# A change to a kernel

A Trainium2 kernel in raw Bass. Each change is traced through the code before it is run; then its result is given, and at the end why.

## The inputs

From the reference program:

~~~python
D_MODEL = 1024
BATCH = 1
SEQ = 256
DEPTH = 2
D_SSD = D_MODEL
SSD_HEADDIM = 64
SSD_HEADS = D_SSD // SSD_HEADDIM
SSD_GROUPS = 4
HEADS_PER_GROUP = SSD_HEADS // SSD_GROUPS
SSD_STATE = 128
CHUNK = 128
CONV_WIDTH = 3
CONV_XBC = D_SSD + 2 * SSD_GROUPS * SSD_STATE
D_SC = D_MODEL
SC_GROUPS = 16
D_MIX = D_SSD + D_SC
D_FF = ((8 * D_MODEL // 3 + 255) // 256) * 256
RMS_EPS = 1e-5
DT_MIN = 1e-3
DT_MAX = 1e-1
IN_COLS = D_SSD + CONV_XBC + 2 * SSD_HEADS + 3 * D_SC
SPLIT_POINTS = (D_SSD,
                D_SSD + CONV_XBC,
                D_SSD + CONV_XBC + SSD_HEADS,
                D_SSD + CONV_XBC + 2 * SSD_HEADS,
                D_SSD + CONV_XBC + 2 * SSD_HEADS + D_SC,
                D_SSD + CONV_XBC + 2 * SSD_HEADS + 2 * D_SC)
_first_inputs = first_inputs
_narrow_inputs = first_inputs
CONV_CH = D_MODEL // 2
CONV_WIDTH_2 = 31
DIFF_QK_DIM = 64
DIFF_V_DIM = 2 * DIFF_QK_DIM
DIFF_HEADS = D_MODEL // 256
MOBA_HEAD_DIM = 64
MOBA_TOPK = 3
def setup_inputs(seed=0):
    out = dict(first_inputs(seed))
    for name, value in second_inputs(seed + 1).items():
        if name != "x":
            out[name + "_2"] = value
    return out
def setup_inputs(seed=0):
    import zlib
    import numpy as np
    out = dict(_drawn_inputs(seed))
    spreads = {}
    factors = {'b_gate_2': 8.0,
     'conv_b_2': 8.0,
     'conv_ln_g_2': 199.419,
     'conv_ln_b_2': 200.0,
     'lam_q1_2': 6.345,
     'lam_k1_2': 8.0,
     'lam_q2_2': 7.489,
     'lam_k2_2': 200.0,
     'diff_subln_g_2': 200.0,
     'b_ff1_2': 7.892,
     'b_ff2_2': 2.874}
    for name, (base, spread) in spreads.items():
        noise = np.random.default_rng([zlib.crc32(name.encode()), seed]).standard_normal(out[name].shape)
        drawn = base * np.exp(spread * noise) if base else spread * noise
        out[name] = __import__('jax').numpy.asarray(drawn.astype(out[name].dtype))
    for name, factor in factors.items():
        out[name] = (out[name] * factor).astype(out[name].dtype)
    return out
~~~

## The kernel

This version passes the check below. Parts that the changes do not touch are left out, as marked.

~~~python
import math
from contextlib import ExitStack
import numpy as np
import concourse.bass as bass
from concourse import mybir
SEQ = 256
D = 1024
P = 128
DEPTH = 2
TOK = SEQ // P
EPS = 1e-5
HEADS = 16
# ... lines 13 to 15 left out
FF_TILES = D_FF // P
FF_PAIRS = FF_TILES // 2
# ... lines 18 to 38 left out
P2 = {}
# ... lines 40 to 42 left out
    P2[_name] = _at
# ... lines 44 to 53 left out
def constants():
# ... lines 55 to 57 left out
    low = i[:, None] >= i[None, :]
# ... lines 59 to 79 left out
class Chain:
    def __init__(self, engine, sem):
        self.engine, self.sem, self.n = engine, sem, 0
# ... lines 83 to 86 left out
    def sync(self, n=None):
        if self.n:
            self.engine.wait_ge(self.sem, self.n if n is None else n)
    def restart(self):
        self.sync()
        self.engine.sem_clear(self.sem)
        self.n = 0
# ... lines 94 to 132 left out
C1 = C1_FFN + 3 * FF_PAIRS
# ... lines 134 to 138 left out
U2_OUT = 28
U2_WO = U2_OUT + 12
U2_FF = U2_WO + 4
U2 = U2_FF + FF2_PAIRS
N_ROW_DMAS = 6
N_FFN_ROW_DMAS = 3 + 4
# ... lines 145 to 150 stand in the diff
DT_CHUNK = 1
PAIR_SLOTS = [12, 14, 16, 18, 20, 22, 24, 26]
GROUP_END = {PAIR_SLOTS[2 * g + 1]: g for g in range(GROUPS)}
ROW_SLOTS = [c - 2 for c in PAIR_SLOTS]
CONV_OPS = {4: 7, 5: 4, 6: 4, 7: 4, 8: 4, 9: 9, 10: 8, 11: 4, 12: 4, 13: 4, 14: 2, 15: 2, 16: 2, 17: 2, 18: 4, 19: 8, 20: 8,
            21: 10, 22: 8, 23: 8, 24: 4, 25: 5}
# ... lines 157 to 159 left out
def build(nc, a, consts, out):
    f32, f32r, bf16, i32 = mybir.dt.float32, mybir.dt.float32r, mybir.dt.bfloat16, mybir.dt.int32
    ALU, ACT, AX = mybir.AluOpType, mybir.ActivationFunctionType, mybir.AxisListType
    ds = bass.ds
    with ExitStack() as ctx:
# ... lines 165 to 172 left out
        nh, nl = inputs[:, :, 0, :], inputs[:, :, 1, :]
# ... lines 174 to 180 left out
        pall2 = sb("params_second", [P, DEPTH, NP2])
        pc1 = sb("params_first_layer", [P, NP1])
        pc2 = sb("params_second_layer", [P, NP2])
        in_cols = sb("input_norm_columns", [P, DEPTH, 2, 8])
        in_col = sb("input_norm_layer", [P, 2, 8])
# ... lines 186 to 190 left out
        tmp = [sb(f"pair{i}", [P, 2, SEQ]) for i in range(5)]
        small = sb("small", [P, 64])
# ... lines 193 to 199 left out
        with ExitStack() as c0:
            prow = sb("param_rows", [P, 16, P], c=c0)
            prow2 = sb("param_rows_second", [P, 4, P], c=c0)
# ... lines 203 to 234 left out
        acc = [ctx.enter_context(nc.psum_tensor(f"bank{i}", [P, 512], f32)) for i in range(4)]
        ring_banks = ctx.enter_context(nc.psum_tensor("ring_banks", [P, 4, 512], f32))
        ring = [ring_banks[:, i, :] for i in range(4)]
        def wide_bank(u, m):
            return ring[2 * (u % 2) + m]
# ... lines 240 to 246 left out
        rows2_loaded, lam_loaded, skip_loaded, skip_ready = sem("rows2_loaded"), sem("lam_loaded"), sem("skip_loaded"), sem("skip_ready")
        rows2_zero, lam_exp, rstd_ready, var_ready, root_ready, half_ready, n_first = sem("rows2_zero"), sem("lam_exp"), sem("rstd_ready"), sem("var_ready"), sem("root_ready"), sem("minus_half_ready"), sem("first_tokens_scaled")
# ... lines 249 to 251 left out
        act_chain, dve_chain = sem("act_chain"), sem("dve_chain")
        zero_ready, pt_ready, p_ready = sem("zero_ready"), sem("params_transposed"), sem("params_ready")
        h_added, ss_ready, first_squares = sem("h_added"), sem("squares_summed"), sem("first_squares")
        n_scaled, n_turned, n_fp, n_hi, n_ready = sem("n_scaled"), sem("n_turned"), sem("n_fp"), sem("n_hi"), sem("n_ready")
        out_mid, out_ready = sem("first_tokens_done"), sem("out_ready")
        in_col_ready = sem("in_col_ready")
# ... lines 258 to 270 left out
        fc_ready, prod_ready, hid_hi, hid_ready, acc_done = sem("fc_ready"), sem("prod_ready"), sem("hid_hi"), sem("hid_ready"), sem("acc_done")
        act_read, lam_done = sem("act_read"), sem("lam_done")
# ... lines 273 to 313 left out
        ident = K("ident")
# ... lines 315 to 432 left out
        def _(pe):
# ... lines 434 to 436 left out
            def low(c, cx, half):
                pe.wait_ge(w_ready, (cx + c) * 2 + (2 * RAW + 1 + half))
# ... lines 439 to 646 left out
            def keep_clock(n, b):
                for _ in range(n):
                    mm(b[:, :], zt[:, 0:P], zt[:, :], start=True, stop=True, skip_group_check=True)
            def turn_params():
# ... lines 651 to 653 left out
                last.then_inc(pt_ready, 1)
            def turned(r, with_params=False):
# ... lines 656 to 664 left out
                for b in range(4):
                    pe.wait_ge(n_scaled, r * 3 + min(b + 1, 3))
                    turn(1, 2 * b)
                    turn(1, 2 * b + 1).then_inc(n_turned, 1)
            pe.sem_inc(chunk_done, SPL)
            pe.wait_ge(zero_ready, 2)
            keep_clock(22, ring[3])
            pe.wait_ge(ident_loaded, 16)
            for l in range(DEPTH):
# ... lines 674 to 678 left out
                if l == 0:
# ... lines 680 to 682 left out
                    last.then_inc(pt_ready, 1)
# ... lines 684 to 777 left out
                for q in range(4):
# ... lines 779 to 781 left out
                    gemm_out(25 + q, cx, ring[2 * half:2 * half + 2], 8 + 4 * (q // 2), q < 2, False)
                    slot(25 + q)
                for q in range(4):
                    half = q % 2
                    pe.wait_ge(mixssd_ready, l * 4 + 2 + 2 * (q // 2))
                    gemm_out(29 + q, cx, ring[2 * half:2 * half + 2], 4 * (q // 2), False, q >= 2, out_mid if q >= 2 else None)
                    if q < 2:
                        slot(29 + q)
                keep_clock(8, acc[3])
# ... lines 791 to 794 left out
                for j in range((FF_PAIRS - 1) // 2):
                    for i in range(2):
                        c, x = C1_FFN + 2 + 3 * i, cx + j * 6
                        v, y = U1_FFN + 2 + 2 * i, ux + j * 4
                        gemm_wide(c, x, y + v + 3, v)
# ... lines 800 to 814 stand in the diff
                    if p:
                        pe.wait_ge(smax, l * 16 + 2 * p)
                    pe.wait_ge(qk_ready, l * 8 + (4 if p < 4 else 8))
                    f, i = p // 4, p % 4
                    for t, (lo, hi) in enumerate(spans):
# ... lines 820 to 825 left out
                def flip(n, b=2):
# ... lines 827 to 830 left out
                    for i in range(3):
                        last = nc.tensor.transpose(acc[b][:, i * P:(i + 1) * P], src[:, i * P:(i + 1) * P], ident)
# ... lines 833 to 948 left out
        def _(pool):
            pool.memset(prow[:, 0:6, :], 0.0).then_inc(zero_ready, 1)
            pool.memset(zt[:], 0.0).then_inc(zero_ready, 1)
            pool.memset(minus_half, -0.5).then_inc(half_ready, 1)
            pool.memset(in_cols[:], 0.0).then_inc(zero_ready, 1)
            def roots(r):
                for t in range(TOK):
                    pool.wait_ge(var_ready, r * 2 + t + 1)
                    nc.gpsimd.tensor_tensor(norm_small[:, 3, t:t + 1], norm_small[:, 2, t:t + 1], minus_half[:, 0:1], ALU.pow).then_inc(root_ready, 1)
            def spread_roots(k, n):
                pool.wait_ge(spread_var, k + 1)
                nc.gpsimd.tensor_tensor(small[:, 24:24 + n], small[:, 16:16 + n], minus_half[:, 0:n], ALU.pow).then_inc(spread_root, 1)
# ... lines 961 to 985 left out
            pool.wait_ge(zero_ready, 3)
# ... lines 987 to 992 left out
            for k in range(4 * DEPTH):
                if k and k % 4 == 0:
                    roots(k // 2 - 1)
                    roots(k // 2)
                if k == 4 * DEPTH - 1:
                    pool.wait_ge(y_done, HEADS // 2 * DEPTH)
                    pool.memset(prow2[:], 0.0).then_inc(rows2_zero, 1)
                if k % 4 == 0:
                    soft_plus(k // 4)
                spread_roots(k, TOK)
            pool.memset(hpad[:, :, 0:TAPS - 1], 0.0).then_inc(zero_ready, 1)
# ... lines 1004 to 1016 stand in the diff
            chain(nc.gpsimd.tensor_tensor(lam, e[:, :, 0], e[:, :, 1], ALU.subtract))
# ... lines 1018 to 1023 stand in the diff
                spread_roots(4 * DEPTH + 2 * l + 1, TOK)
                for m in range(4):
                    pool.wait_ge(ring_free, l * U2 + (UB2 + U2_OUT + 4 + m + RING + 1))
                    if m % 2 == 0:
                        pool.wait_ge(chunk_done, l * C2 + (CB2 + 31 + m // 2 + SPL + 1))
                    x = macc[:, 2 * m:2 * m + 2, :]
                    product = tmp[(0, 1, 3, 4)[m]]
                    nc.gpsimd.tensor_tensor(x, x, product[:], ALU.add).then_inc(pool_added, 1)
                for i in range(2):
                    roots(2 * DEPTH + 1 + 2 * l + i)
        @block.scalar
        def _(act):
            chain = Chain(act, act_chain)
            A = nc.scalar.activation
            def split_hi(c, cx, cr, n=1024, halves=(0, 1)):
                s, t = c % RAW, c % SPL
                if halves == (0,):
# ... lines 1041 to 1044 left out
                for i in halves:
                    A(whi[:, t, i * n:(i + 1) * n], raw[:, s, i * n:(i + 1) * n], ACT.Copy).then_inc(hi_done, 1)
            def multiplied(c, cx):
                act.wait_ge(chunk_done, cx + (c + SPL + 1))
            def square_sum(t, half):
                A(unit(n_tok, t, half), unit(h, t, half), ACT.Square, accum_out=norm_small[:, half, t:t + 1]).then_inc(ss_ready, 1)
            def scale_first(r):
                act.wait_ge(rstd_ready, r - 2 * DEPTH)
                for half in range(2):
                    o, x, y = unit(n_tok, 0, half), unit(h, 0, half), norm_small[:, 3, 0:1]
                    A(o, x, ACT.Identity, bias=norm_small[:, 5, 0:1], scale=y).then_inc(n_first, 1)
            act.wait_ge(zero_ready, 1)
# ... lines 1057 to 1059 left out
            for i, d in enumerate("fb"):
                for q, name in enumerate((f"dt_bias_{d}", f"a_log_{d}")):
                    fetch(nc.scalar, prow[88 + q:89 + q, 2:6:3, 16 * i:16 * i + 16], a[name].unsqueeze(0), ffn_rows_loaded)
            split_hi(0, 0, 0, halves=(0,))
            act.wait_ge(p_ready, 4)
            a_exp = pall1[0:32, :, P1["a_exp"]]
            def input_hi(r, weight):
                for i, k in enumerate(TRANSPOSED):
                    if r == 0 and i == 4:
                        split_hi(0, 0, 0, halves=(1,))
                    act.wait_ge(n_turned, r * 4 + (k // 2 + 1))
                    if i >= 2:
                        act.wait_ge(n_ready, r * 8 + (i - 1))
# ... lines 1073 to 1088 stand in the diff
                act.wait_ge(pc_ready, l * 2 + 1)
                input_hi(l * 2, "norm1")
                split_hi(1, cx, cr, columns(list1, 1))
                if l == 0:
                    act.wait_ge(pt_ready, 2)
                    for q in range(DEPTH):
                        for i in range(2):
                            off, n = P1_LATE + 88 * i, 88 + 2 * i
                            chain(A(pall1[:, q, off:off + n], acc[3][:, (2 * q + i) * P:(2 * q + i) * P + n], ACT.Copy))
                    chain.sync()
                    chain(A(a_exp, a_exp, ACT.Exp))
# ... lines 1100 to 1102 left out
                A(pc1[:, P1_LATE:NP1], pall1[:, ds(l, 1), P1_LATE:NP1].rearrange("p a n -> p (a n)"), ACT.Copy).then_inc(pc_ready, 1)
                def half(b, m):
                    return b[:, m * SEQ:(m + 1) * SEQ]
# ... lines 1106 to 1116 left out
                def heads_exp(p, i):
                    chain.sync()
                    A(decay[:, i, :], decay[:, i, :], ACT.Exp, scale=-1.0).then_inc(exp_ready, 1)
# ... lines 1120 to 1122 left out
                def group_hi(g):
                    act.wait_ge(y3_ready, l * 4 + g + 1)
                    A(hidh[:, 2 * g:2 * g + 2, :], yb, ACT.Copy).then_inc(y_hi, 1)
# ... lines 1126 to 1128 left out
                def extras(c):
                    if c == 5:
                        act.wait_ge(dtT, l + 1)
                        A(dtok[:].rearrange("p a b -> p (a b)"), acc[0][:, 0:128], ACT.Copy).then_inc(dtok_ready, 1)
                    if c == 6:
                        act.wait_ge(cs_done, l + 1)
                        A(sums, acc[2][0:32, :].rearrange("p (d t) -> p d t", d=2), ACT.Copy).then_inc(sums_ready, 1)
                        A(diag[:, 2, :], acc[3][:, 0:128], ACT.Copy).then_inc(cs_ready, 1)
# ... lines 1137 to 1145 left out
                for c in range(9):
                    multiplied(c, cx)
                    if c == DT_CHUNK:
                        act.wait_ge(dt_dve, l * 2 + 1)
                        A(dts[:, 1, :], dts[:, 1, :], ACT.Exp).then_inc(dt_act, 1)
# ... lines 1151 to 1165 left out
                for q in range(4):
# ... lines 1167 to 1173 left out
                    A(tmp[4][:], pair(ring[u % RING]), ACT.Tanh, scale=0.5).then_inc(th_ready, 1)
# ... lines 1175 to 1177 left out
                for j in range(4):
                    c, u = 13 + 3 * j, 12 + 3 * j
                    multiplied(c, cx)
                    A(tmp[0][:], pair(ring[u % RING]), ACT.Copy).then_inc(sc_mid, 1)
# ... lines 1182 to 1195 left out
                    A(hidh[:, 8 + 2 * j:10 + 2 * j, :], tmp[3][:], ACT.Copy).then_inc(mixsc_hi, 1)
# ... lines 1197 to 1211 left out
                def ffn_pair(c, x, xr, u, y, gs, gx, closes=False):
                    n = l * (2 * FF_PAIRS - 1) + (gx + gs) * 2
                    f = fcol[:, gs % 2, :]
                    A(f.rearrange("p (a h t) -> p a h t", a=4, h=2), ffn_cols[:, :, :, ds(gx * 2 + 2 * gs, 2)], ACT.Copy).then_inc(fc_ready, 1)
                    act.wait_ge(fc_ready, l * FF_PAIRS + gx + (gs + 1))
# ... lines 1217 to 1222 left out
                    def tanh():
                        act.wait_ge(taps_done, n + 1)
                        A(tmp[4][:], tmp[0][:], ACT.Tanh, scale=0.5).then_inc(th_ready, 1)
                    multiplied(c, x)
                    A(tmp[2][:], wide_low(u), ACT.Copy).then_inc(low_copied, 1)
                    split_hi(c + 2, x, xr)
                    middle(0, lambda m: tmp[2][:, m, :])
                    if closes:
                        tanh()
                        multiplied(c + 1, x)
                        for m in range(2):
                            k = 2 + m
                            last = A(tmp[1][:, m, :], half(wide_bank(u + 1, 0), m), ACT.Identity, bias=f[:, 12 + k:13 + k], scale=f[:, 4 + k:5 + k])
                        last.then_inc(conv_mid, 1)
                        split_hi(c + 3, x, xr)
                    else:
                        multiplied(c + 1, x)
                        A(tmp[3][:], wide_low(u + 1), ACT.Copy).then_inc(low_copied, 1)
# ... lines 1241 to 1245 left out
                    act.wait_ge(prod_ready, l * FF_PAIRS + gx + (gs + 1))
                    t0 = 2 * (gs % 2)
                    A(hidh[:, t0:t0 + 2, :], tmp[1][:], ACT.Copy).then_inc(hid_hi, 1)
                ffn_pair(C1_FFN, cx, cr, U1_FFN, ux, 0, 0)
                for j in range((FF_PAIRS - 1) // 2):
                    for i in range(2):
                        x, xr, y = cx + j * 6, cr + j * 2, ux + j * 4
                        c = C1_FFN + 2 + 3 * i
                        closes = i == 1 and j == (FF_PAIRS - 1) // 2 - 1
# ... lines 1255 to 1281 stand in the diff
                act.wait_ge(p_ready, 5)
                act.sem_inc(waited, 1)
                A(pc2[:], pall2[:, ds(l, 1), :].rearrange("p a n -> p (a n)"), ACT.Copy).then_inc(pc_ready, 1)
                act.wait_ge(pc_ready, l + (2 * DEPTH + 1))
                def exps(p):
                    for r in range(2):
                        act.wait_ge(smax, l * 16 + 2 * p + r + 1)
                        e = probs[r] if p < 4 else block_probs(2 * p - 4 + r)
                        for t, (lo, hi) in enumerate(spans):
                            k = 2 * r + t
                            last = A(e[:, lo:hi], e[:, lo:hi], ACT.Exp, bias=small[:, k:k + 1], scale=-1.0, accum_out=small[:, 8 + k:9 + k])
                        last.then_inc(e_done, 1)
                def scaled(m):
                    act.wait_ge(block_scales, l * 4 + m + 1)
                    for r in range(2):
                        e = block_probs(4 + 2 * m + r)
                        for t, (lo, hi) in enumerate(spans):
                            last = A(e[:, lo:hi], e[:, lo:hi], ACT.Copy, scale=small[:, 12 + 2 * r + t:13 + 2 * r + t])
                        last.then_inc(p_done, 1)
                def copy_pt(n, b=2):
# ... lines 1302 to 1304 left out
                    A(pt[:, n % 2, :], acc[b][:, 0:384], ACT.Copy).then_inc(pt_copied, 1)
# ... lines 1306 to 1310 left out
                def moba_hi(i):
                    act.wait_ge(pv_done, l * 12 + 6 + 2 * i)
                    A(hidh[:, 4 + i, :], acc[3][:, 0:SEQ], ACT.Copy).then_inc(m_hi, 1)
# ... lines 1314 to 1336 left out
                for c in range(28):
                    kind, b = list2[c][0], ring[c % RING]
                    multiplied(c, cx)
                    if kind == "conv_a":
                        if c:
                            act.wait_ge(h_conv, l * 2 + 1)
                        A(tmp[2][:], pair(b), ACT.Copy).then_inc(act_read, 1)
                    elif kind == "conv_g":
                        A(tmp[3][:], pair(b), ACT.Tanh, scale=0.5).then_inc(act_read, 1)
                    elif kind == "qk":
# ... lines 1347 to 1349 left out
                        A(tmp[i % 2][:], pair(b), ACT.Copy).then_inc(act_read, 1)
                    elif kind == "v":
                        col = 256 * (c - 8) if c < 10 else 512 + 256 * (c - 14)
                        A(vtok[:, :, col:col + 256], b[:, :].rearrange("p (t n) -> p t n", t=2), ACT.Copy).then_inc(act_read, 1)
                    else:
                        k = 2 * (c - 16)
                        A(gates[:, k:k + 2, :], wide_low(c), ACT.Copy).then_inc(gate_low, 1)
                    split_hi(c + 2, cx, cr)
                    if c == 25:
                        for q in range(2):
                            act.wait_ge(o_turned, l * 2 + q + 1)
                            A(hidh[:, 2 * q:2 * q + 2, :], pair(acc[q]), ACT.Copy, scale=p2("subln")).then_inc(o_hi, 1)
# ... lines 1362 to 1368 left out
                for t in range(TOK):
                    A(conv_normed[:, t, :], acc[t][:, :], ACT.Identity, bias=conv_shift[:, t:t + 1], scale=small[:, 24 + t:25 + t]).then_inc(conv_scaled, 1)
# ... lines 1371 to 1379 left out
                for q in range(2):
                    act.wait_ge(cact, l * 2 + q + 1)
                    A(hidh[:, 8 + 2 * q:10 + 2 * q, :], cacc[:, 2 * q:2 * q + 2, :], ACT.Copy).then_inc(chi, 1)
                split_hi(32, cx, cr, columns(list2, 32))
                split_hi(33, cx, cr, columns(list2, 33))
                for q in range(4):
# ... lines 1386 to 1390 left out
                    A(hidh[:, 2 * q:2 * q + 2, :], macc[:, 2 * q:2 * q + 2, :], ACT.Copy, scale=0.5).then_inc(mp_hi, 1)
# ... lines 1392 to 1396 left out
                def ff_pair(c, x, xr, u, y, gs, gx):
                    multiplied(c, x)
                    for m in range(2):
                        k = gx * 2 + (P2["b_ff1"] + 2 * gs + m)
                        last = A(tmp[gs % 3][:, m, :], wide_low(u + gx)[:, m, :], ACT.Identity, bias=pc2[:, ds(k, 1)], scale=1.0)
# ... lines 1402 to 1405 left out
                    A(hidh[:, t0:t0 + 2, :], tmp[3][:], ACT.Copy).then_inc(hid_hi, 1)
                ff_pair(C2_FF, cx, cr, U2_FF, ux, 0, 0)
                for j in range((FF2_PAIRS - 1) // 3):
                    for i in range(3):
                        x, xr, y = cx + j * 6, cr + j * 2, ux + j * 3
                        c = C2_FF + 1 + 2 * i
                        ff_pair(c, x, xr, U2_FF + 1 + i, y, 1 + i, j * 3)
# ... lines 1413 to 1418 stand in the diff
                act.wait_ge(last_mean, t + 1)
                for half in range(2):
                    A(gates[:, 8 + 4 * t + 2 * half:10 + 4 * t + 2 * half, :].rearrange("p a t -> p (a t)"), unit(h, t, half), ACT.Square, bias=mean_var[:, t, 0:1],
                      accum_out=norm_small[:, half, t:t + 1]).then_inc(ss_ready, 1)
        @block.vector
        def _(dve):
            V = nc.vector
            chain = Chain(dve, dve_chain)
            stt, ts, tt = V.scalar_tensor_tensor, V.tensor_scalar, V.tensor_tensor
            MUL, ADD, SUB = ALU.mult, ALU.add, ALU.subtract
            def split_lo(c, cx, halves=(0, 1), n=1024):
                s, t = c % RAW, c % SPL
                for i in halves:
                    dve.wait_ge(hi_done, cx * 2 + (2 * c + i + 1))
                    r = slice(i * n, (i + 1) * n)
                    tt(wlo[:, t, r], raw[:, s, r], whi[:, t, r].bitcast(f32), SUB).then_inc(w_ready, 1)
            def split_quarter(c, cx, i):
                s, t = c % RAW, c % SPL
                dve.wait_ge(hi_done, cx * 2 + (2 * c + i // 2 + 1))
                r = slice(i * 512, i * 512 + 512)
                ins = tt(wlo[:, t, r], raw[:, s, r], whi[:, t, r].bitcast(f32), SUB)
                if i % 2:
                    ins.then_inc(w_ready, 1)
                else:
                    chain(ins)
            def multiplied(c, cx):
                dve.wait_ge(chunk_done, cx + (c + SPL + 1))
            def half(b, m):
                return b[:, m * SEQ:(m + 1) * SEQ]
# ... lines 1448 to 1451 left out
            def ask_roots(sums, n, scale):
                ts(small[:, 16:16 + n], sums, scale, EPS, MUL, ADD).then_inc(spread_var, 1)
# ... lines 1454 to 1462 left out
            def root(r, t, centred):
                v, y = norm_small[:, 2, t:t + 1], norm_small[:, 3, t:t + 1]
                if centred:
                    chain.sync()
                    n = chain(V.bn_aggr(mean_var[:, t, :], stats[:, t, :, :]))
                    yield
                    chain.sync(n)
                    ts(v, mean_var[:, t, 1:2], EPS, None, ADD).then_inc(var_ready, 1)
                else:
                    n = chain(ts(v, norm_small[:, 0, t:t + 1], 1.0 / D, EPS, MUL, ADD))
                    yield
                    chain.sync(n)
                    stt(out=v, in0=norm_small[:, 1, t:t + 1], scalar=1.0 / D, in1=v, op0=MUL, op1=ADD).then_inc(var_ready, 1)
                yield
                if t == 0 and centred:
                    dve.wait_ge(root_ready, r * 2 + 1)
                    stt(out=norm_small[:, 5, 0:1], in0=mean_var[:, 0, 0:1], scalar=-1.0, in1=y, op0=MUL, op1=MUL).then_inc(rstd_ready, 1)
                    yield
            def steps(first, n):
                for _ in range(n):
                    next(first, None)
            def second_tokens(r, first, centred, half_summed=None, summed=None):
# ... lines 1485 to 1487 left out
                if not centred:
                    dve.wait_ge(ss_ready, half_summed)
                    next(second)
                    dve.wait_ge(root_ready, r * 2 + 1)
                    for half_ in range(2):
                        ts(unit(n_tok, 0, half_), unit(h, 0, half_), norm_small[:, 3, 0:1], None, MUL).then_inc(n_first, 1)
                    dve.wait_ge(ss_ready, summed)
# ... lines 1495 to 1497 left out
                for lo, hi in ((0, 256), (256, 512), (512, 1024)):
                    o, x, y = n_tok[:, 1, lo:hi], h[:, 1, lo:hi], norm_small[:, 3, 1:2]
                    if centred:
                        ins = ts(o, x, mean_var[:, 1, 0:1], y, SUB, MUL)
                    else:
                        ins = ts(o, x, y, None, MUL)
                    ins.then_inc(n_scaled, 1)
            def input_lo(r, weight):
                for i, k in enumerate(TRANSPOSED):
                    if r == 0 and i == 4:
                        split_lo(0, 0, halves=(1,))
                    dve.wait_ge(n_hi, r * 8 + (i + 1))
                    stt(out=nl[:, k, :], in0=half(acc[k // 2], k % 2), scalar=p1(weight, k), in1=nh[:, k, :].bitcast(f32),
                        op0=MUL, op1=SUB).then_inc(n_ready, 1)
# ... lines 1512 to 1537 stand in the diff
            dve.sem_inc(ring_free, RING)
            def first_square(t, half_, done):
                x = unit(h, t, half_)
                V.tensor_tensor_reduce(out=unit(n_tok, t, half_), in0=x, in1=x, scale=1.0, scalar=0.0, op0=MUL, op1=ADD,
                                       accum_out=norm_small[:, half_, t:t + 1]).then_inc(done, 1)
            for half_ in range(2):
                dve.wait_ge(x_loaded[half_], 16)
                first_square(0, half_, first_squares)
            first = root(0, 0, False)
            dve.wait_ge(first_squares, 2)
            steps(first, 2)
            for half_ in range(2):
                dve.wait_ge(x_loaded[2 + half_], 16)
                first_square(1, half_, ss_ready)
            second = root(0, 1, False)
            dve.wait_ge(ss_ready, 2)
            steps(second, 2)
            dve.wait_ge(root_ready, 1)
            for half_ in range(2):
                ts(unit(n_tok, 0, half_), unit(h, 0, half_), norm_small[:, 3, 0:1], None, MUL).then_inc(n_first, 1)
            dve.wait_ge(root_ready, 2)
            for lo, hi in ((0, 256), (256, 512), (512, 1024)):
                ts(n_tok[:, 1, lo:hi], h[:, 1, lo:hi], norm_small[:, 3, 1:2], None, MUL).then_inc(n_scaled, 1)
            dve.wait_ge(pt_ready, 1)
            for l in range(DEPTH):
                ts(pall1[:, l, 0:64], ring[0][:, l * P:l * P + 64], 0.5, None, MUL).then_inc(p_ready, 1)
                V.tensor_copy(pall1[:, l, 64:P1_LATE], ring[0][:, l * P + 64:l * P + P1_LATE]).then_inc(p_ready, 1)
            split_lo(0, 0, halves=(0,))
            chain.restart()
            for l in range(DEPTH):
# ... lines 1568 to 1595 left out
                def group_gate(g):
# ... lines 1597 to 1603 left out
                    stt(out=yb, in0=yb, scalar=0.5, in1=zz[:, 2 * g:2 * g + 2, :], op0=MUL, op1=MUL).then_inc(y2_ready, 1)
# ... lines 1605 to 1615 left out
                def group_lo(g):
                    dve.wait_ge(y_hi, l * 4 + g + 1)
                    tt(hidl[:, 2 * g:2 * g + 2, :], yb, hidh[:, 2 * g:2 * g + 2, :].bitcast(f32), SUB).then_inc(mixssd_ready, 1)
# ... lines 1619 to 1644 left out
                for c in range(9):
                    multiplied(c, cx)
                    if c == DT_CHUNK:
# ... lines 1648 to 1650 left out
                        stt(out=u_, in0=x, scalar=-1.0, in1=x, op0=MUL, op1=ALU.min).then_inc(dt_dve, 1)
                        dve.wait_ge(dt_act, l * 2 + 1)
                        ts(w, u_, 1.0, None, ADD).then_inc(dt_dve, 1)
# ... lines 1654 to 1667 left out
                    stt(out=y, in0=tmp[4][:], scalar=1.0, in1=y, op0=ADD, op1=MUL).then_inc(xbc_ready, 1)
                    extras(c)
                for q in range(4):
# ... lines 1671 to 1674 left out
                    stt(out=zz[:, 2 * q:2 * q + 2, :], in0=tmp[4][:], scalar=1.0, in1=pair(ring[u % RING]), op0=ADD, op1=MUL).then_inc(ring_free, 1)
# ... lines 1676 to 1678 left out
                for j in range(4):
# ... lines 1680 to 1686 left out
                    tt(tmp[1][:], tmp[0][:], pair(ring[(u + 1) % RING]), MUL).then_inc(ring_free, 1)
# ... lines 1688 to 1696 left out
                    tt(tmp[3][:], tmp[2][:], pair(ring[(u + 2) % RING]), MUL).then_inc(pb_ready, 1)
# ... lines 1698 to 1702 left out
                    tt(hidl[:, 8 + 2 * j:10 + 2 * j, :], tmp[3][:], hidh[:, 8 + 2 * j:10 + 2 * j, :].bitcast(f32), SUB).then_inc(mixsc_ready, 1)
                    extras(c + 2)
                for c in range(25, 33):
                    if c >= 31:
                        half_ = c - 31
                        for t in range(TOK):
# ... lines 1709 to 1713 left out
                            tt(x, x, ring[2 * half_ + t][:, :], ADD).then_inc(ring_free, 1)
                            if c == 32 and t == 0:
                                first = root(l * 2 + 1, 0, False)
                                dve.wait_ge(ss_ready, l * 8 + 5)
# ... lines 1718 to 1725 left out
                def ffn_pair(c, x, u, y, gs, gx, closes=False):
                    f = fcol[:, gs % 2, :]
                    n = l * (2 * FF_PAIRS - 1) + (gx + gs) * 2
                    def parts_added(side):
                        b = tmp[2 + side]
                        dve.wait_ge(low_copied, n + side + 1)
                        tt(b[:], wide_high(u + side), b[:], ADD).then_inc(ring_free, 1)
                    def taps(side, b, read=taps_done):
                        dve.wait_ge(ring_free, y + (u + side + RING + (1 if read is taps_done else 0)))
# ... lines 1735 to 1755 left out
                    stt(out=tmp[1][:], in0=tmp[0][:], scalar=0.5, in1=tmp[1][:], op0=MUL, op1=MUL).then_inc(prod_ready, 1)
                    if closes:
                        split_lo(c + 3, x, halves=(0,))
                    elif gx + gs:
                        split_lo(c + 4, x)
                    dve.wait_ge(hid_hi, l * FF_PAIRS + gx + (gs + 1))
                    t0 = 2 * (gs % 2)
                    tt(hidl[:, t0:t0 + 2, :], tmp[1][:], hidh[:, t0:t0 + 2, :].bitcast(f32), SUB).then_inc(hid_ready, 1)
                    if closes:
                        split_lo(c + 3, x, halves=(1,))
                ffn_pair(C1_FFN, cx, U1_FFN, ux, 0, 0)
                chain.restart()
                for j in range((FF_PAIRS - 1) // 2):
                    for i in range(2):
                        x, y = cx + j * 6, ux + j * 4
                        c = C1_FFN + 2 + 3 * i
                        closes = i == 1 and j == (FF_PAIRS - 1) // 2 - 1
                        ffn_pair(c, x, U1_FFN + 2 + 2 * i, y, 1 + i, j * 2, closes)
                        if closes:
                            split_lo(c + 4, x)
                    chain.restart()
                for q in range(4):
                    t, half_ = q // 2, q % 2
# ... lines 1779 to 1790 stand in the diff
            dve.wait_ge(zero_ready, 5)
            for l in range(DEPTH):
                cx, ux = l * C2 + CB2, l * U2 + UB2
                dve.wait_ge(in_col_ready, l + 1)
                shifted_lo(l * 2 + 2 * DEPTH, lambda k: in_col[:, 0, k:k + 1], lambda k: in_col[:, 1, k:k + 1], (0, cx) if l else None)
                split_lo(1, cx)
# ... lines 1797 to 1799 left out
                def residual(t, half_):
                    x, cols = unit(h, t, half_), slice(512 * half_, 512 * half_ + 512)
                    n = chain(stt(out=x, in0=unit(n_tok, t, half_), scalar=ALPHA, in1=scale_rows[:, 0, cols], op0=MUL, op1=MUL))
                    chain.sync(n)
                    chain(stt(out=x, in0=scale_rows[:, 1, cols], scalar=ALPHA, in1=x, op0=MUL, op1=ADD))
# ... lines 1805 to 1853 left out
                def block_recip(m):
                    dve.wait_ge(e_done, l * 16 + 10 + 2 * m)
                    V.reciprocal(small[:, 12:16], small[:, 8:12]).then_inc(block_scales, 1)
# ... lines 1857 to 1874 left out
                def extras(c):
# ... lines 1876 to 1878 left out
                    if 2 <= m < 5 and not late or m == 4 and late:
                        k = m - 2 + late
                        dve.wait_ge(m_hi, l * 4 + k + 1)
                        tt(hidl[:, 4 + k, :], acc[3][:, 0:SEQ], hidh[:, 4 + k, :].bitcast(f32), SUB).then_inc(moba_ready, 1)
# ... lines 1883 to 1890 left out
                for c in range(28):
                    kind, b = list2[c][0], ring[c % RING]
                    if kind == "gate":
                        k = 2 * (c - 16)
                        dve.wait_ge(gate_low, l * 12 + c - 15)
                        tt(gates[:, k:k + 2, :], wide_high(c), gates[:, k:k + 2, :], ADD).then_inc(ring_free, 1)
# ... lines 1897 to 1903 left out
                    if kind == "conv_g":
                        j = c // 2
                        stt(out=hpad[:, 2 * j:2 * j + 2, TAPS - 1:], in0=tmp[3][:], scalar=1.0, in1=tmp[2][:], op0=ADD, op1=MUL).then_inc(h_conv, 1)
# ... lines 1907 to 1911 left out
                    if c == 25:
                        for q in range(2):
                            dve.wait_ge(o_hi, l * 2 + q + 1)
                            stt(out=hidl[:, 2 * q:2 * q + 2, :], in0=pair(acc[q]), scalar=p2("subln"), in1=hidh[:, 2 * q:2 * q + 2, :].bitcast(f32),
                                op0=MUL, op1=SUB).then_inc(diff_ready, 1)
# ... lines 1917 to 1939 left out
                def gate_product(c, m):
                    first = c < 30
# ... lines 1942 to 1992 left out
                for c in range(36, 40):
                    if c >= 38:
                        half_ = c - 38
                        for t in range(TOK):
# ... lines 1997 to 2006 left out
                            if c == 39 and t == 0:
                                first = root(l * 2 + (2 * DEPTH + 1), 0, True)
# ... lines 2009 to 2054 left out
                for q in range(4):
# ... lines 2056 to 2066 left out
                    if q == 1:
                        first = root(l * 2 + (2 * DEPTH + 2), 0, True)
# ... lines 2069 to 2127 left out
~~~

## The check

Each version is built for the chip and then run in the instruction-level simulator with its race detector on. The run must end, and the outputs must be finite and agree with the reference within bounds. A version can fail by a data race, a semaphore race, a deadlock, NaN or inf, wrong values, a read of memory that it has not written, or a refusal by the build. The simulator fills memory that was never written with NaN and refuses most reads of bytes that still belong to an earlier tile. The race detector takes semaphore waits and drains, with what follows from them, as order. Queue order serves between TensorE's matmuls and transposes, except in the row-tile case below; on another engine it does not order a compute instruction's write after an earlier compute instruction's read, whatever the distance. It also counts as data races, when nothing orders them, two engines on one PSUM bank and 32-partition quadrant, reads included; two matmuls from different row tiles of one tiling mode into one bank and quadrant; and two Pool instructions in which different Q7 cores both read or both write the same 16 partitions, the cores being counted from each operand's start partition. A wait on an engine's compute instruction covers its earlier compute instructions. Most reads of SBUF or PSUM bytes last written under another tensor's name are refused, padding included.

## Change 1, to the kernel above

~~~diff
--- before.py
+++ after.py
@@ -145,6 +145,7 @@
 N_SECOND_ROW_DMAS = 11 + 1 + 1
 P1_LATE = P1["ffn_w"]
 TRANSPOSED = (0, 2, 1, 3, 4, 6, 5, 7)
+BY_ACT = (3, 5, 7)
 RES_STEP, RES_COLS = 204, 208
 CB2 = DEPTH * C1
 UB2 = DEPTH * U1
@@ -800,15 +801,16 @@
                         if i == 1 and j == (FF_PAIRS - 1) // 2 - 1:
                             pe.wait_ge(ring_free, y + v + 4)
                             gemm(c + 1, x, None, y, [wide_bank(v + 1, 0)], 8, 256, nh, nl)
+                            if l == DEPTH - 1:
+                                pe.wait_ge(rows2_loaded, 16 * N_SECOND_ROW_DMAS)
+                                for q in range(2 * DEPTH):
+                                    last = nc.tensor.transpose(wide_bank(v + 1, 1)[:, q * P:(q + 1) * P], prow2[:, q, :], ident)
+                                last.then_inc(pt_ready, 1)
                         else:
                             gemm_wide(c + 1, x, y + v + 4, v + 1)
                         down(c + 2, x, 2 * i, i == 0 and j == 0, l * FF_PAIRS + j * 2 + (i + 1))
                 down_last(C1 - 1, cx, 0, l * FF_PAIRS + FF_PAIRS)
-                keep_clock(10, ring[3])
-            pe.wait_ge(rows2_loaded, 16 * N_SECOND_ROW_DMAS)
-            for i in range(2 * DEPTH):
-                last = nc.tensor.transpose(ring[2][:, i * P:(i + 1) * P], prow2[:, i, :], ident)
-            last.then_inc(pt_ready, 1)
+                keep_clock(10, ring[1])
             for l in range(DEPTH):
                 cx, ux = l * C2 + CB2, l * U2 + UB2
                 def scores(p):
@@ -1004,13 +1006,13 @@
             pool.memset(scale_rows[:, 1, :], 0.0).then_inc(zero_ready, 1)
             roots(2 * DEPTH - 1)
             pool.wait_ge(lam_loaded, 16 * 4)
+            pool.wait_ge(prod_ready, FF_PAIRS * (DEPTH - 1) + 1)
             chain(nc.gpsimd.tensor_tensor(lamv[:, 0:4:2], lamv[:, 0:4:2], lamv[:, 1:4:2], ALU.mult))
             chain.sync()
             for n in (32, 16, 8, 4, 2):
                 chain(nc.gpsimd.tensor_tensor(lamv[:, 0:4:2, :, 0:n], lamv[:, 0:4:2, :, 0:n], lamv[:, 0:4:2, :, n:2 * n], ALU.add))
                 chain.sync()
             nc.gpsimd.tensor_tensor(small[:, 8:8 + 2 * DEPTH].rearrange("p (l i) -> p i l", i=2), lamv[:, 0:4:2, :, 0], lamv[:, 0:4:2, :, 1], ALU.add).then_inc(lam_done, 1)
-            roots(2 * DEPTH)
             pool.wait_ge(lam_exp, 1)
             e = small[:, 0:2 * DEPTH].rearrange("p (l i) -> p l i", i=2)
             lam, subln = pall2[:, :, P2["lam"]], pall2[:, :, P2["subln"]]
@@ -1018,6 +1020,7 @@
             chain(nc.gpsimd.tensor_tensor(subln, subln, K("one_less_lambda", 2), ALU.mult))
             chain.sync()
             nc.gpsimd.tensor_tensor(lam, lam, K("lambda_init", 2), ALU.add).then_inc(p_ready, 1)
+            roots(2 * DEPTH)
             chain.restart()
             for l in range(DEPTH):
                 spread_roots(4 * DEPTH + 2 * l, 8)
@@ -1073,16 +1076,30 @@
                     A(nh[:, k, :], acc[k // 2][:, (k % 2) * SEQ:(k % 2 + 1) * SEQ], ACT.Copy, scale=p1(weight, k)).then_inc(n_hi, 1)
             def shifted_hi(r, gain, bias):
                 for i, k in enumerate(TRANSPOSED):
-                    y = tmp[i // 2 % 2][:, i % 2, :]
-                    if i % 2 == 0:
-                        act.wait_ge(n_fp, (r - 2 * DEPTH) * 4 + (i // 2 + 1))
-                    else:
-                        act.wait_ge(n_turned, r * 4 + (k // 2 + 1))
-                        if i >= 4:
+                    act.wait_ge(n_turned, r * 4 + (k // 2 + 1))
+                    x = acc[k // 2][:, (k % 2) * SEQ:(k % 2 + 1) * SEQ]
+                    A(nh[:, k, :], x, ACT.Identity, bias=bias(k), scale=gain(k)).then_inc(n_hi, 1)
+                    if i in BY_ACT:
+                        if i > 4:
                             act.wait_ge(n_ready, r * 8 + (i - 3))
-                        chain(A(y, acc[k // 2][:, (k % 2) * SEQ:(k % 2 + 1) * SEQ], ACT.Identity, bias=bias(k), scale=gain(k)))
-                        chain.sync()
-                    A(nh[:, k, :], y, ACT.Copy).then_inc(n_hi, 1)
+                        A(tmp[i // 2 % 2][:, i % 2, :], x, ACT.Identity, bias=bias(k), scale=gain(k)).then_inc(n_fp, 1)
+            def second_params():
+                act.wait_ge(pt_ready, 3)
+                act.wait_ge(zero_ready, 3)
+                for l in range(1, DEPTH):
+                    off = 2 * (l - 1) * P + P2["ln2_g"]
+                    chain(A(in_cols[:, l, :, :].rearrange("p a b -> p (a b)"), ring[3][:, off:off + 16], ACT.Copy))
+                chain(A(in_cols[:, 0, 0, :], ring[3][:, 109:117], ACT.Copy))
+                for l in range(DEPTH):
+                    off = 2 * l * P
+                    chain(A(pall2[:, l, 0:32], ring[3][:, off:off + 32], ACT.Copy, scale=0.5))
+                    chain(A(pall2[:, l, 32:109], ring[3][:, off + 32:off + 109], ACT.Copy))
+                    chain(A(pall2[:, l, 109:233], ring[3][:, off + P:off + P + 124], ACT.Copy, scale=0.5))
+                act.wait_ge(lam_done, 1)
+                chain.restart()
+                A(small[:, 0:2 * DEPTH], small[:, 8:8 + 2 * DEPTH], ACT.Exp).then_inc(lam_exp, 1)
+            def load_in_col(l):
+                A(in_col[:].rearrange("p a b -> p (a b)"), in_cols[:, ds(l, 1), :, :].rearrange("p l a b -> p (l a b)"), ACT.Copy).then_inc(in_col_ready, 1)
             for l in range(DEPTH):
                 cx, cr, ux = l * C1, l * (C1 // RAW), l * U1
                 A(pc1[:, 0:P1_LATE], pall1[:, ds(l, 1), 0:P1_LATE].rearrange("p a n -> p (a n)"), ACT.Copy).then_inc(pc_ready, 1)
@@ -1255,27 +1272,15 @@
                         ffn_pair(c, x, xr, U1_FFN + 2 + 2 * i, y, 1 + i, j * 2, closes)
                         if closes:
                             split_hi(c + 4, x, xr)
+                if l == DEPTH - 1:
+                    second_params()
+                    load_in_col(0)
                 for q in range(4):
                     act.wait_ge(h_added, l * 4 + q + 1)
                     square_sum(q // 2, q % 2)
                 chain.restart()
-            act.wait_ge(pt_ready, 3)
-            act.wait_ge(zero_ready, 3)
-            for l in range(1, DEPTH):
-                off = 2 * (l - 1) * P + P2["ln2_g"]
-                chain(A(in_cols[:, l, :, :].rearrange("p a b -> p (a b)"), ring[2][:, off:off + 16], ACT.Copy))
-            chain(A(in_cols[:, 0, 0, :], ring[2][:, 109:117], ACT.Copy))
-            for l in range(DEPTH):
-                off = 2 * l * P
-                chain(A(pall2[:, l, 0:32], ring[2][:, off:off + 32], ACT.Copy, scale=0.5))
-                chain(A(pall2[:, l, 32:109], ring[2][:, off + 32:off + 109], ACT.Copy))
-                chain(A(pall2[:, l, 109:233], ring[2][:, off + P:off + P + 124], ACT.Copy, scale=0.5))
-            act.wait_ge(lam_done, 1)
-            chain.restart()
-            A(small[:, 0:2 * DEPTH], small[:, 8:8 + 2 * DEPTH], ACT.Exp).then_inc(lam_exp, 1)
             for l in range(DEPTH):
                 cx, cr, ux = l * C2 + CB2, l * (C2 // RAW) + CB2 // RAW, l * U2 + UB2
-                A(in_col[:].rearrange("p a b -> p (a b)"), in_cols[:, ds(l, 1), :, :].rearrange("p l a b -> p (l a b)"), ACT.Copy).then_inc(in_col_ready, 1)
                 act.wait_ge(in_col_ready, l + 1)
                 shifted_hi(l * 2 + 2 * DEPTH, lambda k: in_col[:, 0, k:k + 1], lambda k: in_col[:, 1, k:k + 1])
                 split_hi(1, cx, cr)
@@ -1413,6 +1418,7 @@
                         if l < DEPTH - 1 or i < 2 or j < (FF2_PAIRS - 1) // 3 - 1:
                             split_hi(c + 3, x, xr)
                 if l < DEPTH - 1:
+                    load_in_col(l + 1)
                     scale_first(l * 2 + (2 * DEPTH + 2))
                 chain.restart()
             for t in range(TOK):
@@ -1512,26 +1518,37 @@
             def shifted_lo(r, gain, bias, rest=None):
                 def y(i):
                     return tmp[i // 2 % 2][:, i % 2, :]
-                def low(i):
-                    k = TRANSPOSED[i]
-                    dve.wait_ge(n_hi, r * 8 + (i + 1))
-                    tt(nl[:, k, :], y(i), nh[:, k, :].bitcast(f32), SUB).then_inc(n_ready, 1)
-                for i in range(0, 8, 2):
+                made = {}
+                def full(i):
                     k = TRANSPOSED[i]
                     if i >= 4:
                         dve.wait_ge(n_ready, r * 8 + (i - 3))
                     dve.wait_ge(n_turned, r * 4 + (k // 2 + 1))
-                    ts(y(i), half(acc[k // 2], k % 2), gain(k), bias(k), MUL, ADD).then_inc(n_fp, 1)
-                    if i:
-                        low(i - 2)
-                        low(i - 1)
-                    if i == 4 and rest is not None:
-                        if r % 2:
-                            split_quarter(*rest, 3)
-                        else:
-                            split_lo(*rest, halves=(1,))
-                low(6)
-                low(7)
+                    made[i] = chain(ts(y(i), half(acc[k // 2], k % 2), gain(k), bias(k), MUL, ADD))
+                def low(i):
+                    k = TRANSPOSED[i]
+                    if i in BY_ACT:
+                        dve.wait_ge(n_fp, (r - 2 * DEPTH) * len(BY_ACT) + (BY_ACT.index(i) + 1))
+                    else:
+                        chain.sync(made[i])
+                    dve.wait_ge(n_hi, r * 8 + (i + 1))
+                    tt(nl[:, k, :], y(i), nh[:, k, :].bitcast(f32), SUB).then_inc(n_ready, 1)
+                full(0)
+                full(1)
+                low(0)
+                full(2)
+                low(1)
+                if rest is not None:
+                    if r % 2:
+                        split_quarter(*rest, 3)
+                    else:
+                        split_lo(*rest, halves=(1,))
+                full(4)
+                low(2)
+                low(3)
+                full(6)
+                for i in range(4, 8):
+                    low(i)
             def bn(t, half_):
                 chain(V.bn_stats(stats[:, t, half_, :], unit(h, t, half_)))
             dve.sem_inc(w_ready, 2 * RAW)
@@ -1779,12 +1796,12 @@
                     if q < 3:
                         dve.wait_ge(acc_done, l * 3 + q + 1)
                     else:
-                        first = root(l * 2 + 2, 0, False)
-                        dve.wait_ge(ss_ready, l * 8 + 8)
-                        steps(first, 2)
                         multiplied(C1 - 1, cx)
                     x = unit(h, t, half_)
                     tt(x, x, acc[2 * half_ + t][:, :], ADD).then_inc(h_added, 1)
+                first = root(l * 2 + 2, 0, False)
+                dve.wait_ge(ss_ready, l * 8 + 8)
+                steps(first, 2)
                 dve.sem_inc(ring_free, U1 - U1_FFN - 2 * FF_PAIRS)
                 second_tokens(l * 2 + 2, first, False, l * 8 + 9, l * 8 + 10)
                 chain.restart()
~~~

### Trace

1. Hunks in order.
 - Constant `BY_ACT = (3, 5, 7)`.
 - PE: the four `prow2` transposes move into layer 1's closing FFN pair, into `wide_bank(v + 1, 1)`; `keep_clock` moves from `ring[3]` to `ring[1]`.
 - Pool: a new wait on `prod_ready`; `roots(2 * DEPTH)` moves behind the lambda work.
 - Act: `shifted_hi` rewritten (acc banks, `nh`, `tmp`, `n_hi`, `n_fp`); `second_params` and `load_in_col` become functions.
 - Act: calls to them before the last square sums, and `load_in_col(l + 1)` near the end of each second layer but the last.
 - DVE: `shifted_lo` rewritten (acc banks, `tmp`, `nl`, `n_ready`, chain).
 - DVE: `root(l * 2 + 2)` moves after the q loop.

2. PE transposes. Does `ring[3]` hold them, and is it free? The closing pair has i = 1, so v = U1_FFN + 4 and v + 1 = U1_FFN + 5. Act now reads `ring[3]`, which agrees if U1_FFN is even; its definition is left out, and the use of `ring[1]` for `keep_clock` is consistent with that. `pe.wait_ge(ring_free, y + v + 4)` has the same threshold expression that the else branch gives `gemm_wide`, which fills both banks of its pair. In the previous user, `parts_added` waits `low_copied` before its reading add increments `ring_free`, so Act's and DVE's reads of the pair are covered. The GEMM of c + 1 goes to `wide_bank(v + 1, 0)`, another bank. Where the row DMAs are issued is left out; Pool's printed `rows2_zero` comes at k = 7, after `y_done`, which does not depend on this FFN pair.

3. `keep_clock(10, ring[1])`. Could a reader of unit v still hold `ring[1]`? `down_last` is passed the last pair's count `l * FF_PAIRS + FF_PAIRS`, as the hid count, and that pair's `hid_ready` follows `prod_ready` on DVE, hence the `parts_added` read. The body of `down_last` is left out; the printed counts show nothing against it.

4. Pool order. With DEPTH = 2 and D_FF = 2816, FF_PAIRS = 11, so the new wait is `prod_ready` >= 12, the first pair of layer 1. That pair needs root r = 3, which `roots(2 * DEPTH - 1)` serves before the wait. Then `lam_done` feeds Act's exp, `lam_exp` returns, and `roots(4)` waits `var_ready` 9 and 10. DVE produces those after `ss_ready`, which Act issues after `second_params`. No edge of this runs back: `second_params` needs `pt_ready` 3, from PE before `down(c + 2)`, and `lam_done`; neither needs root 4. The last `hid_hi` precedes `second_params` on Act, so PE's `down_last` is not held.

5. `second_params` and chain. `chain.restart()` waits for all chained writes of `in_cols` and `pall2`, so `load_in_col(0)` reads landed bytes. The second restart at the loop's end has n = 0 and clears a zero semaphore, with no increment in between. `in_cols` was zeroed under `zero_ready` 3, which is awaited. The PE's next write of `ring[3]` comes after its waits on the second layer's norm results, and those follow Act's reads in Act's order.

6. DVE root move. At q = 3 the add no longer sits behind `ss_ready` l * 8 + 8; `steps(first, 2)` comes after all four adds. Act's square sums need `h_added` 1 to 4, all given by then. `steps` completes `var_ready` for t = 0. This closes.

7. `shifted_hi` and `shifted_lo`, counts. `TRANSPOSED` = (0, 2, 1, 3, 4, 6, 5, 7), so the banks `k // 2` for i = 0..7 are 0, 1, 0, 1, 2, 3, 2, 3. For r = 4, `n_fp` counts 1, 2, 3 for i = 3, 5, 7, matching `BY_ACT.index(i) + 1`; for r = 5 the base is 3. Act at i = 5 waits `n_ready` 32 + 2 and at i = 7 waits 32 + 4; DVE reaches low(1) and low(3) without needing those. `full(4)` waits 32 + 1 and `full(6)` 32 + 3, both earlier on its own queue. There is no cycle here, and the tmp slots, reused at i and i - 4, are guarded.

8. Same functions, banks. Does anything keep Act and DVE off one PSUM bank? First trip, r = 4, i = 0. Act: `act.wait_ge(n_turned, 17)`, then `A(nh[:, 0, :], x, ...)` with x = `acc[0][:, 0:256]`. DVE: `full(0)` also waits `n_turned` 17, then `ts(y(0), half(acc[0], 0), ...)`. Both read bank 0 on all 128 partitions.
 Before these reads both engines have only waits on `in_col_ready` and PE's `n_turned`, and neither waits on the other's read. `full(0)` carries no wait on `n_hi`, and Act at i = 0 carries none on a DVE semaphore. DVE's first `n_hi` wait is in `low(0)`, after `full(0)` and `full(1)`.

9. Could a later wait order them indirectly? Act's i = 0 read is followed by i = 1 (bank 1), with no DVE wait until i = 5. DVE's `full(1)` reads bank 1 under `n_turned` alone, against Act's i = 1 and i = 3. A middle trip: `full(4)` reads bank 2 after `n_ready` 33, while Act at i = 4 reads bank 2 after only `n_turned`; again unordered.
 The removed code had DVE read only even i (banks 0 and 2) and Act only odd i (banks 1 and 3). `input_hi`/`input_lo` alternate banks through `n_hi` and `n_ready`. The new form has neither protection. The Trainium skill's PSUM page states that ScalarE and VectorE reads of one bank and quadrant collide, reads against reads included, raise an error and return wrong data.

10. Weighing. The deadlock, chain and parameter suspicions close on the printed waits, apart from the left-out lines named. The reads of `acc[0]` by Act i = 0 and DVE `full(0)` share bank and quadrants, and no wait orders them on any schedule. The race detector should report this at the first second-half norm, as a data race of the PSUM bank kind. Values would otherwise be expected to agree.

Verdict before the run: it fails with a data race (chance of passing: 4 in 100).

### Result

The version failed with a data race.

~~~text
PsumBankConflict: PSUM bank conflict (core 0): Activation READ(bank0) and the earlier DVE READ(bank0) both use PSUM bank 0, partitions 0-31, and nothing orders them: the earlier instruction is DVE instruction #944 and engine Activation is only synchronized with DVE instructions through #941.
Prior Instruction I-18299 : DVE TensorScalarPtr wait:S[n_turned]>=17 out=[dt.float32@pair0_set:[[512, 128], [1, 256]]] in=[dt.float32@bank0_set:[[512, 128], [1, 256]], dt.float32@input_norm_layer_set:[[16, 128], [1, 1]], dt.float32@input_norm_layer_set+8:[[16, 128], [1, 1]]] op0=AluOpType.mult reverse0=False op1=AluOpType.add reverse1=False apply_transpose=False is_tensor_scalar_addr=False is_scalar_tensor_tensor=False is_tensor_tensor_scan=False negate_second_output=False  update:S[dve_chain]++1
Current Instruction I-14978 : ACT Activation wait:S[n_turned]>=17 out=[dt.float32r@input_parts_set:[[4096, 128], [1, 256]]] in=[dt.float32@bank0_set:[[512, 128], [1, 256]], dt.float32@input_norm_layer_set+8:[[16, 128], [1, 1]], dt.float32@input_norm_layer_set:[[16, 128], [1, 1]], 0] func=ActivationFunctionType.Identity  update:S[n_hi]++1
~~~

## Why change 1 failed

Another version passed the same check. Against the failing version (the hunks that bear on the fault; one other is left out):

~~~diff
--- before.py
+++ after.py
@@ -1077,12 +1076,13 @@
             def shifted_hi(r, gain, bias):
                 for i, k in enumerate(TRANSPOSED):
                     act.wait_ge(n_turned, r * 4 + (k // 2 + 1))
+                    if i >= 2:
+                        act.wait_ge(n_ready, r * 8 + (i - 1))
                     x = acc[k // 2][:, (k % 2) * SEQ:(k % 2 + 1) * SEQ]
                     A(nh[:, k, :], x, ACT.Identity, bias=bias(k), scale=gain(k)).then_inc(n_hi, 1)
-                    if i in BY_ACT:
-                        if i > 4:
-                            act.wait_ge(n_ready, r * 8 + (i - 3))
-                        A(tmp[i // 2 % 2][:, i % 2, :], x, ACT.Identity, bias=bias(k), scale=gain(k)).then_inc(n_fp, 1)
+                    if i % 2:
+                        act.wait_ge(n_hi, r * 8 + (i + 1))
+                        A(tmp[i // 2 % 2][:, 1, :], nh[:, k, :].bitcast(f32), ACT.Identity, bias=bias(k), scale=-1.0).then_inc(n_fp, 1)
             def second_params():
                 act.wait_ge(pt_ready, 3)
                 act.wait_ge(zero_ready, 3)
@@ -1518,37 +1518,21 @@
             def shifted_lo(r, gain, bias, rest=None):
                 def y(i):
                     return tmp[i // 2 % 2][:, i % 2, :]
-                made = {}
-                def full(i):
-                    k = TRANSPOSED[i]
-                    if i >= 4:
-                        dve.wait_ge(n_ready, r * 8 + (i - 3))
-                    dve.wait_ge(n_turned, r * 4 + (k // 2 + 1))
-                    made[i] = chain(ts(y(i), half(acc[k // 2], k % 2), gain(k), bias(k), MUL, ADD))
-                def low(i):
-                    k = TRANSPOSED[i]
-                    if i in BY_ACT:
-                        dve.wait_ge(n_fp, (r - 2 * DEPTH) * len(BY_ACT) + (BY_ACT.index(i) + 1))
+                for i, k in enumerate(TRANSPOSED):
+                    dve.wait_ge(n_hi, r * 8 + (i + 1))
+                    if i % 2:
+                        dve.wait_ge(n_fp, (r - 2 * DEPTH) * 4 + (i // 2 + 1))
                     else:
-                        chain.sync(made[i])
-                    dve.wait_ge(n_hi, r * 8 + (i + 1))
-                    tt(nl[:, k, :], y(i), nh[:, k, :].bitcast(f32), SUB).then_inc(n_ready, 1)
-                full(0)
-                full(1)
-                low(0)
-                full(2)
-                low(1)
-                if rest is not None:
-                    if r % 2:
-                        split_quarter(*rest, 3)
-                    else:
-                        split_lo(*rest, halves=(1,))
-                full(4)
-                low(2)
-                low(3)
-                full(6)
-                for i in range(4, 8):
-                    low(i)
+                        if i >= 4:
+                            dve.wait_ge(n_ready, r * 8 + (i - 3))
+                        n = chain(ts(y(i), nh[:, k, :].bitcast(f32), -1.0, bias(k), MUL, ADD))
+                        chain.sync(n)
+                    stt(out=nl[:, k, :], in0=half(acc[k // 2], k % 2), scalar=gain(k), in1=y(i), op0=MUL, op1=ADD).then_inc(n_ready, 1)
+                    if i == 3 and rest is not None:
+                        if r % 2:
+                            split_quarter(*rest, 3)
+                        else:
+                            split_lo(*rest, halves=(1,))
             def bn(t, half_):
                 chain(V.bn_stats(stats[:, t, half_, :], unit(h, t, half_)))
             dve.sem_inc(w_ready, 2 * RAW)
~~~

In layer 0 of the second half, r = 4, `shifted_hi` and `shifted_lo` both start at i = 0, k = 0, behind the same PE event, `n_turned` >= 17. Act issues `A(nh[:, k, :], x, ACT.Identity, ...)` and DVE issues `full(0)`'s `ts(y(i), half(acc[k // 2], k % 2), ...)`. Both read `acc[0]`, columns 0 to 255, on 128 partitions. Neither waits on the other: DVE first waits on `n_hi` in `low(0)`, and Act first on `n_ready` at i = 5. The message names this pair, DVE I-18299 and Act I-14978, with Act synchronized only through DVE #941 and the read being #944. The rule, that two engines on one bank and quadrant need an order even for reads, comes from the check and the message; the Trainium skill's PSUM page agrees.

The repair cures it. DVE's only bank read is now the `stt` into `nl`, behind `dve.wait_ge(n_hi, r * 8 + (i + 1))`; its `ts` and Act's second `A` read `nh` instead. Act's new `act.wait_ge(n_ready, r * 8 + (i - 1))` puts each return to a bank, such as i = 2 on bank 0, after DVE's read at i - 2.

By that page a chip would be harmed when the reads overlap: error 1004 and mostly wrong data (not run).

The trace in hindsight. The forecast was right. Step 8 decided it, naming the very pair, bank and `n_turned` 17 of the message; step 7's banks 0, 1, 0, 1, 2, 3, 2, 3 recount correctly, as does step 9's even/odd split that protected the old code. One false step, harmless: step 8's "only waits on `in_col_ready` and PE's `n_turned`". `dve.wait_ge(zero_ready, 5)` stands just before the loop, and Act earlier waits on `h_added`; the true fact is that none covers the other engine's read. Steps 2, 3 and 5 rest partly on left-out lines: the value of `U1_FFN`, the body of `down_last`, and PE's next write of `ring[3]`. The failing run stopped before settling the later steps; the passing version keeps the `ring[3]`, lambda and `root` moves, which supports them in the simulator.

To carry over. When a change lets ScalarE and VectorE both read the same PSUM tile, look for a wait between the two engines' reads of each bank and quadrant: a shared wait on the producing matmul orders neither against the other.
